# A change to a kernel

A Trainium2 kernel in raw Bass for eight cores. Each change is traced through the code before it is run; then its result is given, and at the end why.

## The inputs

From the reference program:

~~~python
D_MODEL = 1024
BATCH = 16
SEQ = 2048
DEPTH = 2
D_MIX = D_MODEL
HEAD_DIM = 64
ATTN_WIDTH = D_MIX // 2
N_ATTN_HEADS = ATTN_WIDTH // HEAD_DIM
GCONV_WIDTH = D_MIX // 4
CCONV_WIDTH = D_MIX - ATTN_WIDTH - GCONV_WIDTH
DILATED_PAIRS = ((128, 1), (512, 4), (2048, 16))
ATTN_BLOCK = 128
GCONV_K = 3
CCONV_K = 31
D_FF = 11 * D_MODEL // 4
IN_SPLITS = (ATTN_WIDTH, ATTN_WIDTH, ATTN_WIDTH,
             GCONV_WIDTH, GCONV_WIDTH, GCONV_WIDTH,
             CCONV_WIDTH, CCONV_WIDTH)
D_IN = sum(IN_SPLITS)
RMS_EPS = 1e-6
LN_EPS = 1e-5
kernel_name = "hybrid_dilated_attn_gconv_conformer_macaron"
def setup_inputs(seed: int = 0) -> dict:
    key = jax.random.key(seed)
    ks = jax.random.split(key, 20)
    f32 = jnp.float32
    def nrm(k, shape, fan_in):
        return jax.random.normal(k, shape, f32) * (fan_in ** -0.5)
    def gain(k, shape):
        return 1.0 + 0.01 * jax.random.normal(k, shape, f32)
    return {
        "x": jax.random.normal(ks[0], (BATCH, SEQ, D_MODEL), f32),
        "w_in": nrm(ks[1], (DEPTH, D_MODEL, D_IN), D_MODEL),
        "w_out": nrm(ks[2], (DEPTH, D_MIX, D_MODEL), D_MIX),
        "gconv_w": nrm(ks[3], (DEPTH, GCONV_K, GCONV_WIDTH), GCONV_K),
        "cconv_w": nrm(ks[4], (DEPTH, CCONV_K, CCONV_WIDTH), CCONV_K),
        "cconv_b": 0.01 * jax.random.normal(ks[5], (DEPTH, CCONV_WIDTH), f32),
        "cln_g": gain(ks[6], (DEPTH, CCONV_WIDTH)),
        "cln_b": 0.01 * jax.random.normal(ks[7], (DEPTH, CCONV_WIDTH), f32),
        "ffn1_wg": nrm(ks[8], (DEPTH, D_MODEL, D_FF), D_MODEL),
        "ffn1_wu": nrm(ks[9], (DEPTH, D_MODEL, D_FF), D_MODEL),
        "ffn1_wd": nrm(ks[10], (DEPTH, D_FF, D_MODEL), D_FF),
        "ffn2_wg": nrm(ks[11], (DEPTH, D_MODEL, D_FF), D_MODEL),
        "ffn2_wu": nrm(ks[12], (DEPTH, D_MODEL, D_FF), D_MODEL),
        "ffn2_wd": nrm(ks[13], (DEPTH, D_FF, D_MODEL), D_FF),
        "norm_ffn1": gain(ks[14], (DEPTH, D_MODEL)),
        "norm_mix": gain(ks[15], (DEPTH, D_MODEL)),
        "norm_ffn2": gain(ks[16], (DEPTH, D_MODEL)),
        "norm_final": gain(ks[17], (D_MODEL,)),
    }
~~~

## The kernel

This version passes the check below. Parts that the changes do not touch are left out, as marked.

~~~python
import contextlib
import numpy as np
import concourse.bass as bass
import concourse.mybir as mybir
from concourse.bass_utils import run_bass_kernel_spmd
F32 = mybir.dt.float32
BF16 = mybir.dt.bfloat16
ALU = mybir.AluOpType
AF = mybir.ActivationFunctionType
D = 1024
S = 2048
DFF = 2816
DIN = 2816
NCH = 8
NFC = 22
NT = 4
TS = 512
N_CORES = 8
SEQ_PER_CORE = 2
PL = 100
# ... lines 21 to 26 left out
class Prog:
# ... lines 28 to 33 left out
    def op(self, eng, fn, reads=(), writes=(), dma_key=None, nd=1):
        o = _Op()
        o.idx = len(self.ops)
        o.eng = eng
        o.fn = fn
        o.is_dma = dma_key is not None
        o.key = dma_key
        o.signal = False
        o.sigidx = 0
        o.count = 0
        deps = set()
        for s in reads:
            w = self.last_writer.get(s)
            if w is not None:
                deps.add(w)
        for s in writes:
            w = self.last_writer.get(s)
            if w is not None:
                deps.add(w)
            for r in self.readers.get(s, ()):
                deps.add(r)
        for s in reads:
            self.readers.setdefault(s, []).append(o.idx)
        for s in writes:
            self.readers[s] = []
            self.last_writer[s] = o.idx
        deps.discard(o.idx)
        if o.is_dma:
            c = self.dma_counts.get(dma_key, 0) + nd
            self.dma_counts[dma_key] = c
            o.count = c
        o.deps = deps
        self.ops.append(o)
        return o.idx
# ... lines 68 to 75 left out
    def emit(self, nc, final_wait_ops=()):
# ... lines 77 to 87 left out
        with contextlib.ExitStack() as st:
            sems = {e: st.enter_context(nc.semaphore("s_" + e)) for e in COMPUTE}
            dsems = {k: st.enter_context(nc.semaphore("d_" + str(k))) for k in self.dma_counts}
# ... lines 91 to 94 left out
            def run_stream(ename, eobj):
                waited = {}
                for o in streams.get(ename, []):
                    need = {}
                    for d in o.deps:
                        do = ops[d]
                        if do.is_dma:
                            sem, val, k = dsems[do.key], 16 * do.count, ("d", do.key)
                        else:
                            if self._skip(do, ename):
                                continue
                            sem, val, k = sems[do.eng], do.sigidx, ("c", do.eng)
                        if need.get(k, (None, 0))[1] < val:
                            need[k] = (sem, val)
                    for k, (sem, val) in need.items():
                        if waited.get(k, 0) >= val:
                            continue
                        waited[k] = val
                        eobj.wait_ge(sem, val)
                    ins = o.fn(eobj)
# ... lines 115 to 117 left out
                    elif o.signal:
                        ins.then_inc(sems[o.eng], 1)
# ... lines 120 to 124 left out
            def _(e):
                run_stream("sp", e)
            @block.tensor
            def _(e):
                run_stream("pe", e)
            @block.scalar
            def _(e):
                run_stream("act", e)
            @block.vector
            def _(e):
                run_stream("dve", e)
            @block.gpsimd
            def _(e):
                run_stream("pool", e)
def build_program(nseq, layers):
# ... lines 140 to 155 left out
    K = 1024
    ABYTES = 172 * K
    H_o, R_o, Y_o, SB0 = 64 * K, 96 * K, 96 * K, 128 * K
    with contextlib.ExitStack() as st:
        sb = lambda n, s, d: st.enter_context(nc.sbuf_tensor(n, s, d))
        A = sb("A", [128, ABYTES // 2], BF16)
        WS = [sb("WS%d" % i, [128, 8, 128], F32) for i in range(NWS)]
        WB = [sb("WB%d" % i, [128, 8, 128], BF16) for i in range(NWB)]
        PAR = sb("PAR", [128, NPAR], F32)
        BIASB = sb("BIASB", [128, 12, 256], BF16)
        HALO = sb("HALO", [128, 4], BF16)
        IDF = sb("IDF", [128, 160], F32)
        IDB = sb("IDB", [128, 128], BF16)
        ONEB = sb("ONEB", [128, 128], BF16)
        ONEF = sb("ONEF", [128, 128], F32)
# ... lines 171 to 176 stand in the diff
        def rb(off, n):
            return A[:, off // 2: off // 2 + n]
        def rf(off, n):
            return A[:, off // 2: off // 2 + 2 * n].bitcast(F32)
        def ps(b):
            return ["P%d" % b]
        X = rf(0, NT * NCH * TS).rearrange("p (n c t) -> p n c t", n=NT, c=NCH)
        H = rb(H_o, NT * NCH * TS).rearrange("p (n c t) -> p n c t", n=NT, c=NCH)
        def xs(c, tt, n=1):
            return rg((tt * NCH + c) * 2 * K, 2 * K * n)
        def hs_(c, tt, n=1):
            return rg(H_o + (tt * NCH + c) * K, K * n)
        def tsl(tt):
            return slice(tt * TS, (tt + 1) * TS)
# ... lines 191 to 197 left out
        def emission(P, plan):
            cnt = {"sg": 0, "zb": 0, "e": 0, "pt": 0, "ev": 0, "fb": 0, "cb": 0}
            def nxt(k, n):
                v = cnt[k] % n
                cnt[k] += 1
                return v
            P.op("sp", lambda e: e.dma_start(out=PAR[:], in_=par_d), writes=["PAR"], dma_key="cPAR")
            P.op("sp", lambda e: e.dma_start(out=IDF[:], in_=ident_d), writes=["IDF"], dma_key="cIDF")
# ... lines 206 to 211 stand in the diff
                i = q
                P.op("sp", lambda e, q=q, i=i: e.dma_start(
                    out=WS[i][:].rearrange("p a b -> p (a b)"), in_=mask_d[:, q * 1024:(q + 1) * 1024]),
                    writes=["WS%d" % i], dma_key="WS%d" % i)
                P.op("pool", lambda e, q=q, i=i: e.tensor_copy(
                    out=BIASB[:, q * 4:(q + 1) * 4, :],
                    in_=WS[i][:].rearrange("p a b -> p (a b)").rearrange("p (t c) -> p t c", t=4)),
                    reads=["WS%d" % i], writes=["BIASB"])
            def wload(n):
                src, nk = plan[n]
# ... lines 222 to 236 left out
            bg = []
            def bg_step(n=1):
                for _ in range(n):
                    if bg:
                        bg.pop(0)()
            def bg_drain():
                bg_step(len(bg))
            def norm_tiles(gcol0, tiles, final=None, folds="dve"):
# ... lines 245 to 264 left out
                def scale(tt, c, si):
                    dst = H[:, tt, c, :] if final is None else X[:, tt, c, :]
# ... lines 267 to 280 left out
                nop = lambda: None
                return (a["q"] + a["f"] + b["q"][0:2] + a["t"] + [b["q"][2]] + a["r"] + [b["q"][3], a["s"][0], b["f"][0], a["s"][1], b["f"][1],
                        a["s"][2], b["f"][2], a["s"][3], b["f"][3]] + a["s"][4:] + [nop, nop] + b["t"] + [nop, nop] + b["r"] + b["s"])
            def ffn(l, which, gcol0, after, early):
                Wg, Wu, Wd = wg_d[which][l], wu_d[which][l], wd_d[which][l]
                for half in range(2):
# ... lines 287 to 289 left out
                    for fc in range(NFC):
                        jg = wtile(Wg[fc], 8)
# ... lines 292 to 316 left out
                    for dc in range(NCH):
                        js = [wtile(Wd[dc, :, 0:8, :], 8), wtile(Wd[dc, :, 8:16, :], 8), wtile(Wd[dc, :, 16:22, :], 6)]
                        for tl, tt in enumerate(tiles):
                            by = 4 + nxt("ev", 2)
                            for pc_ in range(3):
# ... lines 322 to 329 left out
                                for fc in fcs:
                                    areads += rg(R_o + (fc * 1024 + tl * TS) * 2, TS * 2)
                                P.op("pe", mmd, reads=["WB%d" % js[pc_]] + areads, writes=ps(by))
                            P.op("dve", lambda e, by=by, dc=dc, tt=tt: e.scalar_tensor_tensor(
                                out=X[:, tt, dc, :], in0=PS[by], scalar=0.5, in1=X[:, tt, dc, :],
# ... lines 335 to 341 stand in the diff
                    for c in range(NCH):
                        i = e.matmul(PS[b], lhsT=WB[j][:, c, :], rhs=H[:, tt, c, :], start=(c == 0), stop=(c == NCH - 1))
                    return i
                P.op("pe", mm, reads=["WB%d" % j] + hs_(0, tt, NCH), writes=ps(b))
            def yoff(yc, tt):
                return Y_o + (yc * S + tt * TS) * 2
            CT_o = 96 * K
            GDG_o = 100 * K
            U_o = (101 * K, 105 * K)
            GT_o = (116 * K, 118 * K)
            GB_o = (109 * K, 170 * K)
            DGC_o = (144 * K, 146 * K)
            V_o = (128 * K, 136 * K)
            UR_o = (148 * K, 32 * K)
            URW = 2080
            V = [rf(o, S) for o in V_o]
            UR = [rb(o, 4 * URW).rearrange("p (g x) -> p g x", g=4) for o in UR_o]
            def gconv_setup(l, j, ct_o=CT_o, gdg_o=GDG_o, gx_o=GT_o, gb_o=GB_o):
                pc = l * PL + 24 + j * 3
                DG = rb(gdg_o, 3 * 128).rearrange("p (k m) -> p k m", k=3)
                P.op("pool", lambda e: e.memset(HALO[:, 2 * j:2 * j + 2], 0.0), writes=["HALO%d" % j])
                P.op("dve", lambda e: e.tensor_tensor(
                    out=DG, in0=IDF[:, 0:128].unsqueeze(1).to_broadcast([128, 3, 128]),
                    in1=PAR[:, pc:pc + 3].unsqueeze(2).to_broadcast([128, 3, 128]), op=ALU.mult),
# ... lines 366 to 384 left out
                def conv(tt, b):
                    go = gb_o[tt % len(gb_o)]
                    to = ct_o + (tt % 2) * 2 * K
                    T = rb(to, TS + 2)
                    def cv(e):
                        for k in range(3):
                            i = e.matmul(PS[b], lhsT=DG[:, k, :], rhs=T[:, k:k + TS], start=(k == 0), stop=(k == 2))
                        return i
                    P.op("pe", cv, reads=rg(gdg_o, 768) + rg(to, 2 * TS + 4), writes=ps(b))
                    yo = yoff(4 + j, tt)
                    P.op("dve", lambda e: e.tensor_tensor(out=rb(yo, TS), in0=PS[b], in1=rf(go, TS), op=ALU.mult),
                         reads=ps(b) + rg(go, 2 * K), writes=rg(yo, TS * 2))
                return x, c, g, conv
            def cconv_setup(l, j):
                pc = l * PL + 30 + j * 32
                pb = l * PL + 94 + j
                DG = rb(DGC_o[j], 1024).rearrange("p (a m) -> p a m", m=32)
                P.op("dve", lambda e: e.tensor_tensor(
                    out=DG, in0=IDF[:, 128:160].unsqueeze(1).to_broadcast([128, 32, 32]),
                    in1=PAR[:, pc:pc + 32].unsqueeze(2).to_broadcast([128, 32, 32]), op=ALU.mult),
                    reads=["IDF", "PAR"], writes=rg(DGC_o[j], 2 * K))
                U = rb(U_o[j], S)
                def gate(tt, jw, b):
                    go = GT_o[tt % 2]
                    zproj(jw, tt, b)
                    P.op("act", lambda e: e.activation(out=rf(go, TS), in_=PS[b], func=AF.Tanh, scale=0.5),
                         reads=ps(b), writes=rg(go, 2 * K))
                def val(tt, jw, b):
                    go = GT_o[tt % 2]
                    zproj(jw, tt, b)
# ... lines 415 to 432 stand in the diff
                            for g in range(4):
                                i = e.matmul(PS[b][32 * g:32 * g + 32, :], lhsT=DG[:, g * 8 + q, :],
# ... lines 435 to 450 stand in the diff
                    mr, rr = rg(MEAN_o + tt * 2 * K, 2 * K), rg(RSC_o + tt * 2 * K, 2 * K)
                    P.op("pool", lambda e: e.tensor_tensor(out=MEAN[:, tsl(tt)], in0=V[0][:, tsl(tt)], in1=V[1][:, tsl(tt)], op=ALU.add),
                         reads=vr[0] + vr[1], writes=mr)
                    so = [SQV_o + (2 * (tt % 2) + j) * 2 * K for j in range(2)]
                    for j in range(2):
                        P.op("act", lambda e, j=j: e.activation(out=rf(so[j], TS), in_=V[j][:, tsl(tt)], func=AF.Square),
                             reads=vr[j], writes=rg(so[j], 2 * K))
                    P.op("pool", lambda e: e.tensor_tensor(out=RSC[:, tsl(tt)], in0=rf(so[0], TS), in1=rf(so[1], TS), op=ALU.add),
                         reads=rg(so[0], 2 * K) + rg(so[1], 2 * K), writes=rr)
                def stats(tt):
                    mr, rr = rg(MEAN_o + tt * 2 * K, 2 * K), rg(RSC_o + tt * 2 * K, 2 * K)
                    for b, src, sr in ((4, MEAN, mr), (5, RSC, rr)):
                        P.op("pe", lambda e, b=b, src=src: e.matmul(PS[b], lhsT=ONEF[:], rhs=src[:, tsl(tt)], start=True, stop=True),
                             reads=sr + ["ONEF"], writes=ps(b))
                def moments(tt):
                    mr, rr = rg(MEAN_o + tt * 2 * K, 2 * K), rg(RSC_o + tt * 2 * K, 2 * K)
                    mo = SQV_o + (tt % 2) * 4 * K
                    P.op("dve", lambda e: e.tensor_scalar(out=MEAN[:, tsl(tt)], in0=PS[4], scalar1=1.0 / 256, scalar2=None, op0=ALU.mult),
                         reads=ps(4), writes=mr)
                    P.op("act", lambda e: e.activation(out=rf(mo, TS), in_=MEAN[:, tsl(tt)], func=AF.Square),
                         reads=mr, writes=rg(mo, 2 * K))
                    P.op("dve", lambda e: e.scalar_tensor_tensor(out=RSC[:, tsl(tt)], in0=PS[5], scalar=1.0 / 256, in1=rf(mo, TS),
                                                                 op0=ALU.mult, op1=ALU.subtract),
                         reads=ps(5) + rg(mo, 2 * K), writes=rr)
                def rs():
                    r = rg(RSC_o, 8 * K)
                    P.op("act", lambda e: e.activation(out=RSC, in_=RSC, func=AF.Ln, scale=1.0, bias=EPS[:, 1:2]), reads=r + ["EPS"], writes=r)
                    P.op("act", lambda e: e.activation(out=RSC, in_=RSC, func=AF.Exp, scale=-0.5), reads=r, writes=r)
                def apply(h, j):
                    t = slice(h * 1024, (h + 1) * 1024)
                    no = NRM_o[(2 * h + j) % 2]
                    NR = rf(no, 1024)
                    nr = rg(no, 4 * K)
                    P.op("dve", lambda e: e.tensor_tensor(out=NR, in0=V[j][:, t], in1=MEAN[:, t], op=ALU.subtract),
                         reads=rg(V_o[j] + h * 4 * K, 4 * K) + rg(MEAN_o + h * 4 * K, 4 * K), writes=nr)
                    P.op("dve", lambda e: e.tensor_tensor(out=NR, in0=NR, in1=RSC[:, t], op=ALU.mult),
                         reads=nr + rg(RSC_o + h * 4 * K, 4 * K), writes=nr)
                    yo = yoff(6 + j, 2 * h)
                    P.op("act", lambda e: e.activation(out=rb(yo, 1024), in_=NR, func=AF.Silu, bias=PAR[:, pbb + j:pbb + j + 1],
                                                       scale=PAR[:, pg + j:pg + j + 1]),
# ... lines 491 to 504 stand in the diff
                r, b = i // nb, i % nb
                if dil == 1:
                    return view[:, b * 128:(b + n) * 128]
                return view.rearrange("p (m r) -> p r m", r=dil)[:, r, b * 128:(b + n) * 128]
# ... lines 509 to 514 stand in the diff
                res = []
                state = {}
                def group(which, tt):
# ... lines 518 to 530 stand in the diff
                return res
# ... lines 532 to 538 stand in the diff
                def trs(e):
                    for k in range(8):
                        i = e.transpose(out=psb[:, k * 128:(k + 1) * 128], in_=tokset(VT, o, half * 8 + k), identity=IDB[:])
                    return i
                rd = rg(vo + half * 2 * K, 2 * K) if o == 0 else rg(vo, 4 * K)
                P.op("pe", trs, reads=rd + ["IDB"], writes=ps(b))
                P.op("act", lambda e: e.copy(out=VOB[slot].rearrange("p b (x f) -> p b x f", f=64)[:, :, 0:4:3, :],
                                             in_=psb.rearrange("p (b a f) -> p b a f", a=2, f=64)),
                     reads=ps(b), writes=rg(VO_o + 4 * K * slot, 4 * K))
            def attention(l, projs, fillers, late):
                units = []
                for t in range(4):
                    units.append((2, t, [(4 * t + j, 128) for j in range(4)], True))
                for r in range(4):
                    for p in range(2):
                        units.append((1, r, [(4 * r + 2 * p, 256), (4 * r + 2 * p + 1, 256 if p == 0 else 128)], p == 1))
# ... lines 555 to 601 stand in the diff
                    o, quad, blocks, last = units[u]
                    g0 = 6 * hp + 2 * (2 - o)
# ... lines 604 to 620 stand in the diff
                        for pi in sorted({st_[1] for st_ in steps}):
                            rd += rg(PT_o + 2 * K * pi, 2 * K)
                        for sl in sorted({(g0 + st_[0] // 8) % 4 for st_ in steps}):
                            rd += rg(VO_o + 4 * K * sl, 4 * K)
                        P.op("pe", f, reads=rd, writes=ps(4 + a))
                    if not last:
                        return
                    for a in range(2):
                        src = PS[4 + a]
                        sl = rg(ND_o[a], 8 * K)
                        if o == 2:
                            dst = ND[a].rearrange("p (m r) -> p r m", r=16)[:, 4 * quad:4 * quad + 4, :]
                            src = src.rearrange("p (r m) -> p r m", r=4)
                            P.op("dve", lambda e, dst=dst, src=src: e.tensor_copy(out=dst, in_=src), reads=ps(4 + a), writes=sl)
                            continue
                        if o == 1:
                            dst = ND[a].rearrange("p (m r) -> p r m", r=4)[:, quad, :]
                        else:
                            dst = ND[a][:, tsl(quad)]
# ... lines 640 to 644 left out
                def finish(hp, quad):
# ... lines 646 to 650 left out
                    def ln(a):
                        dst, src = (R_[0:64, :], ND[0][64:128, t]) if a == 0 else (R_[64:128, :], ND[1][0:64, t])
                        P.op("act", lambda e: e.activation(out=dst, in_=src, func=AF.Ln), reads=nr[a], writes=rr)
                    def ex():
                        P.op("act", lambda e: e.activation(out=R_, in_=R_, func=AF.Exp, scale=-1.0), reads=rr, writes=rr)
                    def mul():
                        for a in range(2):
                            rows = slice(64 * a, 64 * a + 64)
# ... lines 659 to 665 stand in the diff
                scores(1)
                for n in range(80):
                    hp, u = n // 20, n % 20
                    values(n)
                    while u == 19 and fin:
                        fin.pop(0)()
# ... lines 672 to 675 left out
                    for _ in range(nfill.get(u, 0)):
                        if fillers:
                            fillers.pop(0)()
                    if u in side and hp + side[u][0] < 4:
                        transposes(hp + side[u][0], side[u][1])
                    for fn in late.get(n, ()):
                        fn()
            def mixer(l, after):
                Win = w_in_d[l]
                for tt in (2, 3):
# ... lines 686 to 714 stand in the diff
                    cc[j][0](2, wts[j][0], zb())
                    if j == 0:
                        gconv(0, cb())
                    bg_step(2)
                    cc[j][1](2, wts[j][1], zb())
                    if j == 0:
# ... lines 721 to 761 stand in the diff
                    if k == 0 and tt > 0:
                        st1["f"][3](tt - 1, 6 + nxt("fb", 2))
# ... lines 764 to 773 stand in the diff
                        jw = wtile(Wout[dc], 8)
                        for tt in (2 * half, 2 * half + 1):
                            b = nxt("zb", 4)
                            def mm(e, jw=jw, b=b, tt=tt):
                                for yc in range(NCH):
                                    i = e.matmul(PS[b], lhsT=WB[jw][:, yc, :], rhs=rb(yoff(yc, tt), TS),
# ... lines 780 to 791 left out
                bg_drain()
# ... lines 793 to 800 left out
            def program():
                order = [(s, l, k) for s in range(nseq) for l in layers for k in range(3)]
                goff = (0, 8, 16)
                def tail(s, tiles, nexts):
                    steps = norm_tiles(2 * PL, tiles, final=lambda tt: store_x(s, tt))
# ... lines 806 to 815 left out
                for n, (s, l, k) in enumerate(order):
                    if n + 1 < len(order) and order[n + 1][0] == s:
                        _, l2, k2 = order[n + 1]
# ... lines 819 to 833 left out
        _, plan = emission(Prog(), [])
        P = Prog()
        finals, _ = emission(P, plan)
        P.emit(nc, final_wait_ops=finals)
# ... lines 838 to 863 left out
    for tid in range(12):
# ... lines 865 to 878 left out
def kernel(**inputs):
    x = np.asarray(inputs["x"], np.float32)
    nb = x.shape[0]
# ... lines 882 to 892 left out
~~~

## The check

Each version is built for the chip and then run in the instruction-level simulator with its race detector on. The run must end, and the outputs must be finite and agree with the reference within bounds. A version can fail by a data race, a semaphore race, a deadlock, NaN or inf, wrong values, a read of memory that it has not written, or a refusal by the build. The simulator fills memory that was never written with NaN and refuses most reads of bytes that still belong to an earlier tile.

## Change 1, to the kernel above

~~~diff
--- before.py
+++ after.py
@@ -171,6 +171,7 @@
         EPS = sb("EPS", [128, 2], F32)
         PSUM = st.enter_context(nc.psum_tensor("psum", [128, 8, TS], F32))
         PS = [PSUM[:, i, :] for i in range(8)]
+        us_d = [nc.dram_tensor("ushift%d" % j, [128, 2080], BF16, kind="Internal").ap() for j in range(2)]
         xsp_d = nc.dram_tensor("xspill", [2, 128, NCH, TS], F32, kind="Internal").ap()
         def rg(off, nbytes):
             return ["R%d" % g for g in range(off // 1024, (off + nbytes - 1) // 1024 + 1)]
@@ -206,6 +207,10 @@
             P.op("pool", lambda e: e.tensor_copy(out=IDB[:], in_=IDF[:, 0:128]), reads=["IDF"], writes=["IDB"])
             P.op("pool", lambda e: e.memset(ONEB[:], 1.0), writes=["ONEB"])
             P.op("pool", lambda e: e.memset(ONEF[:], 1.0), writes=["ONEF"])
+            P.op("pool", lambda e: e.memset(rb(128 * K, 32), 0.0), writes=rg(128 * K, 64))
+            for j in range(2):
+                P.op("sp", lambda e, j=j: e.dma_start(out=us_d[j][:, 0:31], in_=rb(128 * K, 31)), reads=rg(128 * K, 62),
+                     writes=["US%d_0" % j], dma_key="US%d_0" % j)
             P.op("pool", lambda e: e.memset(EPS[:, 0:1], RMS_EPS), writes=["EPS"])
             P.op("pool", lambda e: e.memset(EPS[:, 1:2], LN_EPS), writes=["EPS"])
             for q in range(3):
@@ -335,7 +340,7 @@
                                 op0=ALU.mult, op1=ALU.add),
                                 reads=ps(by) + xs(dc, tt), writes=xs(dc, tt))
                             if dc > 0 or tl > 0:
-                                bg_step(2)
+                                bg_step(3)
                     bg_drain()
             def zproj(j, tt, b):
                 def mm(e):
@@ -415,18 +420,17 @@
                     P.op("dve", lambda e: e.scalar_tensor_tensor(out=U[:, tsl(tt)], in0=rf(go, TS), scalar=1.0, in1=PS[b],
                                                                  op0=ALU.add, op1=ALU.mult),
                          reads=ps(b) + rg(go, 2 * K), writes=rg(U_o[j] + tt * K, K))
-                def pads():
-                    P.op("pool", lambda e: e.memset(UR[j][:, :, 0:32], 0.0),
-                         writes=rg(UR_o[j], 8 * URW) + ["UR%d_%d" % (j, t) for t in range(NT)])
-                def shift(tt):
+                def shift(h):
+                    ur = ["UR%d_%d" % (j, h)]
+                    P.op("sp", lambda e: e.dma_start(out=us_d[j][:, 31 + h * 1024:31 + (h + 1) * 1024], in_=U[:, h * 1024:(h + 1) * 1024]),
+                         reads=rg(U_o[j] + 2 * h * K, 2 * K), writes=["US%d_%d" % (j, h)], dma_key="US%d_%d" % (j, h))
+                    lo, hi = (0, 1052) if h == 0 else (1052, 2076)
                     def f(e):
-                        r = []
-                        for d in range(4):
-                            for g in range(4):
-                                r.append(e.dma_start(out=UR[j][32 * d:32 * d + 32, g, 31 - d + tt * TS:31 - d + (tt + 1) * TS],
-                                                     in_=U[32 * g:32 * g + 32, tsl(tt)]))
-                        return r
-                    P.op("sp", f, reads=rg(U_o[j] + tt * K, K), writes=["UR%d_%d" % (j, tt)], dma_key="UR%d_%d" % (j, tt), nd=16)
+                        return [e.dma_start(out=UR[j][:, g, lo:hi],
+                                            in_=bass.AP(us_d[j].tensor, 32 * g * URW + lo, [[1, 4], [URW, 32], [1, hi - lo]]))
+                                for g in range(4)]
+                    P.op("sp", f, reads=["US%d_0" % j, "US%d_%d" % (j, h)], writes=ur + (rg(UR_o[j], 8 * URW) if h == 0 else []),
+                         dma_key="UR%d_%d" % (j, h), nd=4)
                 def conv(tt, b):
                     def cv(e):
                         for q in range(8):
@@ -435,16 +439,16 @@
                                              rhs=UR[j][:, g, tt * TS + 4 * q:tt * TS + 4 * q + TS],
                                              start=(q == 0), stop=(q == 7), skip_group_check=True)
                         return i
-                    P.op("pe", cv, reads=rg(DGC_o[j], 2 * K) + rg(UR_o[j], 8 * URW) + ["UR%d_%d" % (j, t) for t in range(tt + 1)],
+                    P.op("pe", cv, reads=rg(DGC_o[j], 2 * K) + rg(UR_o[j], 8 * URW) + ["UR%d_%d" % (j, t) for t in range(tt // 2 + 1)],
                          writes=ps(b))
                     P.op("act", lambda e: e.activation(out=V[j][:, tsl(tt)], in_=PS[b], func=AF.Identity,
                                                        bias=PAR[:, pb:pb + 1], scale=1.0),
                          reads=ps(b) + ["PAR"], writes=rg(V_o[j] + tt * 2 * K, 2 * K))
-                return gate, val, pads, shift, conv
+                return gate, val, shift, conv
             def cconv_ln(l):
                 pg = l * PL + 96
                 pbb = l * PL + 98
-                MEAN_o, RSC_o, SQV_o, NRM_o = 32 * K, 40 * K, 148 * K, (101 * K, 105 * K)
+                MEAN_o, RSC_o, SQV_o, NRM_o = 48 * K, 56 * K, 148 * K, (101 * K, 105 * K)
                 MEAN, RSC = rf(MEAN_o, S), rf(RSC_o, S)
                 def sums(tt):
                     vr = [rg(V_o[j] + tt * 2 * K, 2 * K) for j in range(2)]
@@ -491,14 +495,13 @@
                          reads=nr + ["PAR"], writes=rg(yo, 2 * K))
                 return sums, stats, moments, rs, apply
             DILS = (1, 4, 16)
-            QKV_o = (49 * K, 32 * K)
-            RC_o = 44 * K
+            QKV_o = (32 * K, 48 * K)
+            RC_o = 168 * K
             ND_o = (128 * K, 136 * K)
             VO_o, PT_o = 144 * K, 160 * K
             ND = [rf(o, S) for o in ND_o]
-            RC = rf(RC_o, 1024)
             VOB = [rb(VO_o + 4 * K * i, 2048).rearrange("p (b w) -> p b w", w=256) for i in range(4)]
-            PT = [rb(PT_o + 2 * K * i, 1024).rearrange("p (a w) -> p a w", a=2) for i in range(4)]
+            PT = [rb(PT_o + 2 * K * i, 1024).rearrange("p (k w) -> p k w", k=2) for i in range(4)]
             def tokset(view, o, i, n=1):
                 dil = DILS[o]
                 nb = 16 // dil
@@ -509,6 +512,10 @@
             def vones():
                 for i in range(4):
                     P.op("pool", lambda e, i=i: e.memset(VOB[i][:, :, 64:192], 1.0), writes=rg(VO_o + 4 * K * i, 4 * K))
+            def qzeros(i):
+                for a in range(2):
+                    P.op("pool", lambda e, a=a: e.memset(rb(QKV_o[i] + 4 * K * a, S)[64 - 64 * a:128 - 64 * a, :], 0.0),
+                         writes=rg(QKV_o[i] + 4 * K * a, 4 * K))
             def projections(l, hp):
                 Win = w_in_d[l]
                 base = QKV_o[hp % 2]
@@ -518,13 +525,19 @@
                     if tt == 0:
                         state["w"] = wtile(Win[4 * which + hp], 8)
                     b = 6 + nxt("fb", 2)
-                    off = base + which * 4 * K
-                    dst = rb(off, S)[:, tsl(tt)]
+                    off = base + (0, 8 * K, 12 * K)[which]
                     zproj(state["w"], tt, b)
-                    if tt % 2 == 0:
-                        P.op("act", lambda e: e.copy(out=dst, in_=PS[b]), reads=ps(b), writes=rg(off + tt * K, K))
-                    else:
-                        P.op("dve", lambda e: e.tensor_copy(out=dst, in_=PS[b]), reads=ps(b), writes=rg(off + tt * K, K))
+                    eng = "act" if tt % 2 == 0 else "dve"
+                    for a in range(2 if which == 0 else 1):
+                        if which == 0:
+                            rows = slice(64 * a, 64 * a + 64)
+                            dst, src, wr = rb(off + 4 * K * a, S)[rows, tsl(tt)], PS[b][rows, :], rg(off + 4 * K * a + tt * K, K)
+                        else:
+                            dst, src, wr = rb(off, S)[:, tsl(tt)], PS[b], rg(off + tt * K, K)
+                        if eng == "act":
+                            P.op("act", lambda e, dst=dst, src=src: e.copy(out=dst, in_=src), reads=ps(b), writes=wr)
+                        else:
+                            P.op("dve", lambda e, dst=dst, src=src: e.tensor_copy(out=dst, in_=src), reads=ps(b), writes=wr)
                 for which in (2, 1, 0):
                     for tt in range(NT):
                         res.append(lambda which=which, tt=tt: group(which, tt))
@@ -532,7 +545,7 @@
             def transposes(hp, g):
                 o, half = 2 - g // 2, g % 2
                 slot = (6 * hp + g) % 4
-                vo = QKV_o[hp % 2] + 8 * K
+                vo = QKV_o[hp % 2] + 12 * K
                 VT = rb(vo, S)
                 b = 6 + nxt("fb", 2)
                 psb = PS[b].bitcast(BF16)
@@ -555,47 +568,37 @@
                 for t in range(8):
                     units.append((0, t // 2, [(2 * t, 256), (2 * t + 1, 256 if t < 7 else 128)], t % 2 == 1))
                 fin = []
-                def krd(off, o, blocks):
+                def krd(off, o, blocks, m=1):
                     if o == 0:
                         lo, hi = blocks[0][0], min(16, blocks[-1][0] + 2)
-                        return rg(off + lo * 256, (hi - lo) * 256)
-                    return rg(off, 4 * K)
+                        return [x for a in range(m) for x in rg(off + a * 4 * K + lo * 256, (hi - lo) * 256)]
+                    return rg(off, 4 * K * m)
                 def scores(n):
                     hp, u = n // 20, n % 20
                     base = QKV_o[hp % 2]
-                    QT, KT = rb(base, S), rb(base + 4 * K, S)
+                    QZ, KT = rb(base, 2 * S).rearrange("p (a s) -> p a s", a=2), rb(base + 8 * K, S)
                     o, quad, blocks, _ = units[u]
                     sb_ = 2 * (n % 2)
                     pi = n % 4
-                    wid = sum(w for _, w in blocks)
+                    nb = 16 // DILS[o]
+                    tid = 2 * hp + 4 - 2 * o
                     def f(e):
-                        c0 = 0
+                        for k in range(2):
+                            if o == 2:
+                                bias = BIASB[:, tid:tid + 2, 0:128].unsqueeze(2).to_broadcast([128, 2, 2, 128])
+                            else:
+                                bias = BIASB[:, tid:tid + 2, :]
+                            e.matmul(PS[sb_ + k], lhsT=IDB[:], rhs=bias, start=True, stop=False, skip_group_check=True)
                         for m, (i, w) in enumerate(blocks):
-                            for a in range(2):
-                                rows = slice(a * 64, (a + 1) * 64)
-                                e.matmul(PS[sb_ + a][:, c0:c0 + w], lhsT=tokset(KT[rows, :], o, i),
-                                         rhs=tokset(QT[rows, :], o, i, w // 128), start=(m == 0), stop=False,
-                                         skip_group_check=True)
-                            c0 += w
-                        for a in range(2):
-                            tid = 2 * hp + a + 4 - 2 * o
-                            if o == 2:
-                                ins = e.matmul(PS[sb_ + a], lhsT=IDB[:],
-                                               rhs=BIASB[:, tid, 0:128].unsqueeze(1).to_broadcast([128, 4, 128]),
-                                               start=False, stop=True, skip_group_check=True)
-                            elif wid == 512:
-                                ins = e.matmul(PS[sb_ + a], lhsT=IDB[:],
-                                               rhs=BIASB[:, tid, :].unsqueeze(1).to_broadcast([128, 2, 256]),
-                                               start=False, stop=True, skip_group_check=True)
-                            else:
-                                for (c0, w) in ((0, 256), (256, 128)):
-                                    ins = e.matmul(PS[sb_ + a][:, c0:c0 + w], lhsT=IDB[:], rhs=BIASB[:, tid, 0:w],
-                                                   start=False, stop=True, skip_group_check=True)
+                            k, c0 = (m // 2, 128 * (m % 2)) if o == 2 else (m, 0)
+                            r, b = i // nb, i % nb
+                            q = QZ if o == 0 else QZ.rearrange("p a (m r) -> p a r m", r=DILS[o])[:, :, r, :]
+                            ins = e.matmul(PS[sb_ + k].rearrange("p (a q) -> p a q", a=2)[:, :, c0:c0 + w], lhsT=tokset(KT, o, i),
+                                           rhs=q[:, :, b * 128:b * 128 + w], start=False, stop=True, skip_group_check=True)
                         return ins
-                    P.op("pe", f, reads=krd(base, o, blocks) + krd(base + 4 * K, o, blocks) + ["IDB", "BIASB"],
+                    P.op("pe", f, reads=krd(base, o, blocks, 2) + krd(base + 8 * K, o, blocks) + ["IDB", "BIASB"],
                          writes=ps(sb_) + ps(sb_ + 1))
-                    P.op("act", lambda e: e.activation(out=PT[pi][:, :, 0:wid], in_=PSUM[:, sb_:sb_ + 2, 0:wid],
-                                                       func=AF.Exp, scale=0.125),
+                    P.op("act", lambda e: e.activation(out=PT[pi], in_=PSUM[:, sb_:sb_ + 2, :], func=AF.Exp, scale=0.125),
                          reads=ps(sb_) + ps(sb_ + 1), writes=rg(PT_o + 2 * K * pi, 2 * K))
                 def values(n):
                     hp, u = n // 20, n % 20
@@ -604,17 +607,16 @@
                     for a in range(2):
                         steps = []
                         if o == 0 and quad > 0 and blocks[0][0] % 4 == 0:
-                            steps.append((blocks[0][0] - 1, (n - 1) % 4, 384, 128, 0))
-                        c0 = 0
-                        for (i, w) in blocks:
+                            steps.append((blocks[0][0] - 1, (n - 1) % 4, 1, 128, 128, 0))
+                        for m, (i, w) in enumerate(blocks):
+                            k, c0 = (m // 2, 128 * (m % 2)) if o == 2 else (m, 0)
                             wv = w if not (o == 0 and i % 4 == 3) else 128
-                            steps.append((i, n % 4, c0, wv, (i % 4) * 128))
-                            c0 += w
+                            steps.append((i, n % 4, k, c0, wv, (i % 4) * 128))
                         first = blocks[0][0] % 4 == 0
                         def f(e, a=a, steps=steps, first=first):
-                            for m, (i, pi, c0, w, d0) in enumerate(steps):
+                            for m, (i, pi, k, c0, w, d0) in enumerate(steps):
                                 ins = e.matmul(PS[4 + a][:, d0:d0 + w], lhsT=VOB[(g0 + i // 8) % 4][:, i % 8, a * 128:(a + 1) * 128],
-                                               rhs=PT[pi][:, a, c0:c0 + w], start=(first and m == 0), stop=(m == len(steps) - 1),
+                                               rhs=PT[pi][:, k, a * 256 + c0:a * 256 + c0 + w], start=(first and m == 0), stop=(m == len(steps) - 1),
                                                skip_group_check=True)
                             return ins
                         rd = []
@@ -659,7 +661,7 @@
                             P.op("dve", lambda e, rows=rows, a=a: e.tensor_tensor(out=Yv[rows, :], in0=ND[a][rows, t], in1=R_[rows, :],
                                                                                   op=ALU.mult),
                                  reads=nr[a] + rr, writes=yw)
-                    return [lambda: (ln(0), ln(1)), lambda: (ex(), mul())]
+                    return [lambda: (ln(0), ln(1), ex()), mul]
                 nfill = {19: 2, 0: 1, 1: 1, 2: 1, 3: 1, 5: 1, 7: 1, 9: 1, 11: 1, 13: 1, 15: 1}
                 side = {1: (0, 2), 4: (0, 3), 8: (0, 4), 10: (0, 5), 12: (1, 0), 14: (1, 1)}
                 scores(0)
@@ -686,29 +688,28 @@
                     P.op("sp", lambda e, tt=tt: e.dma_start(out=xsp_d[tt - 2], in_=X[:, tt, :, :]),
                          reads=xs(0, tt, NCH), writes=["DX%d" % tt], dma_key="XS%d" % tt)
                 def reload(tt):
-                    P.op("sp", lambda e: e.dma_start(out=X[:, tt, :, :], in_=xsp_d[tt - 2]),
+                    P.op("act", lambda e: e.dma_start(out=X[:, tt, :, :], in_=xsp_d[tt - 2]),
                          reads=["DX%d" % tt], writes=xs(0, tt, NCH), dma_key="XR%d" % tt)
-                bg.extend(norm_tiles(l * PL + 8, [2, 3], folds="pool"))
+                bg.extend(norm_tiles(l * PL + 8, [2, 3], folds="dve"))
                 cc = [cconv_setup(l, j) for j in range(2)]
                 gx, gc, gb, gconv = gconv_setup(l, 0)
                 zb = lambda: nxt("zb", 4)
                 cb = lambda: 4 + nxt("cb", 2)
-                def pair(j, tts, extra=()):
-                    gate, val, pads, shift, conv = cc[j]
+                def pair(j):
+                    gate, val, shift, conv = cc[j]
                     jg, jv = wtile(Win[20 + j], 8), wtile(Win[18 + j], 8)
-                    for tt in tts:
-                        gate(tt, jg, zb())
-                        bg_step(2)
-                    for tt in tts:
-                        val(tt, jv, zb())
-                        bg_step(2)
-                pair(0, (0, 1))
-                pair(1, (0, 1))
+                    for fn, jw in ((gate, jg), (val, jv)):
+                        for tt in (0, 1):
+                            fn(tt, jw, zb())
+                            bg_step(2)
+                pair(0)
+                pair(1)
                 jx, jc, jb = wtile(Win[16], 8), wtile(Win[14], 8), wtile(Win[12], 8)
                 for fn, jw in ((gx, jx), (gc, jc), (gb, jb)):
                     for tt in (0, 1):
                         fn(tt, jw, zb())
                         bg_step(2)
+                cc[0][2](0)
                 wts = []
                 for j in range(2):
                     wts.append((wtile(Win[20 + j], 8), wtile(Win[18 + j], 8)))
@@ -721,41 +722,36 @@
                         gconv(1, cb())
                     bg_step(2)
                 bg_drain()
+                cc[1][2](0)
                 for j in range(2):
-                    cc[j][2]()
-                    for tt in range(3):
-                        cc[j][3](tt)
-                for j in range(2):
+                    cc[j][3](0, cb())
                     cc[j][0](3, wts[j][0], zb())
                     cc[j][1](3, wts[j][1], zb())
-                    cc[j][3](3)
+                    cc[j][2](1)
                 jx, jc, jb = wtile(Win[16], 8), wtile(Win[14], 8), wtile(Win[12], 8)
-                order = [(gx, jx, 2), (gx, jx, 3), (gc, jc, 2), (gc, jc, 3), (gb, jb, 2), (gb, jb, 3)]
-                convs = [(0, 0), (0, 1), (0, 2), (1, 0), (1, 1), (0, 3), (1, 2), (1, 3)]
-                for n, (j, tt) in enumerate(convs):
-                    cc[j][4](tt, cb())
-                    if n in (0, 1, 2, 3, 4, 6):
-                        fn, jw, t2 = order.pop(0)
-                        fn(t2, jw, zb())
-                gconv(2, zb())
-                gconv(3, zb())
                 sums, stats, moments, rs, apply = cconv_ln(l)
-                nop = lambda: None
-                bg.extend([lambda: sums(0), lambda: sums(1), nop, lambda: stats(0), lambda: (moments(0), sums(2)), lambda: stats(1),
-                           lambda: (moments(1), sums(3)), nop, lambda: stats(2), lambda: moments(2), lambda: stats(3), lambda: moments(3),
-                           rs] + [lambda h=h, j=j: apply(h, j) for h in range(2) for j in range(2)] + [vones])
+                conv = lambda j, tt: (lambda: cc[j][3](tt, cb()))
+                for fn in [conv(0, 1), lambda: gx(2, jx, zb()), conv(1, 1), lambda: sums(0), lambda: gx(3, jx, zb()),
+                           lambda: gc(2, jc, zb()), lambda: gc(3, jc, zb()), conv(0, 2), lambda: gb(2, jb, zb()), conv(1, 2),
+                           lambda: sums(1), lambda: gb(3, jb, zb()), conv(0, 3), lambda: gconv(2, zb()), conv(1, 3), lambda: sums(2),
+                           lambda: gconv(3, zb())]:
+                    fn()
+                qzeros(0)
                 projs = [projections(l, hp) for hp in range(4)]
-                for fn in projs[0]:
+                steps = [lambda: stats(0), lambda: (moments(0), sums(3)), lambda: stats(1), lambda: moments(1), lambda: stats(2),
+                         lambda: moments(2), lambda: stats(3), lambda: (moments(3), rs()), None, lambda: apply(0, 0), lambda: apply(0, 1),
+                         lambda: apply(1, 0)]
+                for fn, step in zip(projs[0], steps):
                     fn()
-                    bg_step(2)
-                bg_drain()
-                transposes(0, 0)
-                transposes(0, 1)
+                    if step is not None:
+                        step()
+                apply(1, 1)
+                qzeros(1)
                 fillers = projs[1] + projs[2] + projs[3]
                 st1 = {}
                 def g1(k, tt):
                     if k == 0 and tt == 0:
-                        st1["f"] = gconv_setup(l, 1, 49 * K, 61 * K, (53 * K, 55 * K), (57 * K, 59 * K))
+                        st1["f"] = gconv_setup(l, 1, 32 * K, 44 * K, (36 * K, 38 * K), (40 * K, 42 * K))
                     if tt == 0:
                         st1[k] = wtile(Win[(17, 15, 13)[k]], 8)
                     st1["f"][k](tt, st1[k], 6 + nxt("fb", 2))
@@ -764,10 +760,13 @@
                 for tt in range(NT):
                     for k in range(3):
                         fillers.append(lambda k=k, tt=tt: g1(k, tt))
+                vones()
+                transposes(0, 0)
+                transposes(0, 1)
                 for _ in range(2):
                     fillers.pop(0)()
-                attention(l, projs, fillers, {76: [lambda: st1["f"][3](3, 6 + nxt("fb", 2))], 77: [lambda: reload(3)]})
-                reload(2)
+                attention(l, projs, fillers, {76: [lambda: st1["f"][3](3, 6 + nxt("fb", 2))], 78: [lambda: reload(2)]})
+                reload(3)
                 Wout = w_out_d[l]
                 for half in range(2):
                     for dc in range(NCH):
~~~

### Trace

1. Hunks in order.
 - `us_d`: two internal DRAM tensors [128, 2080] bf16.
 - Preamble: pool zeroes 64 bytes at 128K; two DMAs put 31 zero columns into `us_d`, under `US%d_0`.
 - ffn: `bg_step(3)` replaces `bg_step(2)`.
 - cconv: `pads` goes; `shift` now takes a half h, goes through DRAM and fills `UR` with 4 DMAs; conv reads `UR%d_0` and, for tt 2 and 3, also `UR%d_1`.
 - `cconv_ln`: `MEAN_o`, `RSC_o` move to 48K, 56K; `SQV_o` stays 148K.
 - Attention layout: QKV at 32K and 48K, Q in two zero-padded 4K copies, K at +8K, V at +12K, `RC_o` 168K, PT indexed by k.
 - `qzeros`, projections, transposes: follow that layout.
 - scores and values: bias matmul first, both heads in one matmul, banks 0 to 3 and 4, 5.
 - finish steps regrouped; reloads move to the act queue and a new order.
 - mixer: convs, gates, `sums` and projections interleaved anew.
 - g1 buffers move to 32K through 44K.

2. Preamble and `us_d` columns. The memset writes R128 and the DMA reads R128, so the pool wait exists. The pad covers columns 0 to 30. shift(0) writes 31 to 1054, shift(1) writes 1055 to 2078. Column 2079 stays unwritten. The replica read takes source column lo + d + x with d up to 3: for h=0 the last is 1051 + 3 = 1054; for h=1 it is 2075 + 3 = 2078. No unwritten column is read. h=1 begins at 1052, so it needs columns of h=0, and `reads=["US%d_0" % j, "US%d_%d" % (j, h)]` covers both.

3. Is the replica the same function? Before, UR[32d+p, g, 31-d+t] held U[32g+p, t]. Now it holds us[32g+p, x+d] = U[32g+p, x+d-31]. These agree. The source AP is [4, 32, n] against a [128, n] destination, the same 128·n elements; whether the builder accepts the differing dims is not printed. The destination takes partitions from dim 0 only, as the Trainium skill's SBUF page requires; the irregular steps are all on the DRAM side.

4. Does conv wait for enough columns? conv reads tt·512 + 4q for 512 columns. tt=0 ends at 540. tt=1 ends at 512 + 28 + 512 = 1052, exactly the h=0 range. tt=3 ends at 2076, the h=1 end. `range(tt // 2 + 1)` gives {0}, {0}, {0,1}, {0,1}. The waits match the columns.

5. Semaphore counts. `US0_0` carries the pad DMA (wait 16) and then shift(0) (wait 32). The second has a write-after-write dependence on the first, so the two are never in flight together. `UR0_h` counts 4 per use and the next use waits on conv readers. Each threshold is complete before it can be met.

6. The h=1 replica declares `ur + (rg(...) if h == 0 else [])`, that is only `UR0_1`, not R148 upward. Its own start is safe against earlier users, since sp already waited for them at h=0. The open question is a later writer of that region which does not wait for `UR0_1`. Extents: `UR_o = (148 * K, 32 * K)`, with 4·2080·2 = 16640 bytes each, so UR[0] is 148K to 164.25K and UR[1] is 32K to 48.25K.

7. Mixer order by hand. After `cc[1][2](0)`:
 - j=0: conv(0,0), gate 3, val 3, shift(1) of j=0.
 - j=1: conv(1,0), gate, val, shift(1) of j=1.
 - List: conv(0,1), gx(2), conv(1,1), **sums(0)**, gx(3), gc(2), gc(3), conv(0,2), gb(2), conv(1,2), sums(1), gb(3), conv(0,3), gconv(2), conv(1,3), sums(2), gconv(3).

 So sums(0) runs before conv(0,2), conv(0,3), conv(1,2) and conv(1,3).

8. What sums(0) writes: `so = [SQV_o + (2 * (tt % 2) + j) * 2 * K ...]` gives 148K and 150K, 2K each, by the act Squares. UR[0], g=0 occupies 148K to 148K+4160. Byte 2048 is column 1024, so the second Square lands on columns 1024 to 2047 of g=0. Replica h=1 writes columns 1052 to 2075 there, bytes 2104 to 4151. The overlap is bytes 2104 to 4095 on all partitions.

9. Is that pair ordered? The Square writes R150 and R151. Their last writer is the h=0 replica (the h=1 one did not name them); their readers are conv(0,0) and conv(0,1). Both convs read only `UR0_0`. V[0] and V[1] at tt 0 come from conv(0,0) and conv(1,0), again h=0 only. Between shift(1) and sums(0) PE runs gate, val, gx and those convs; none names `UR0_1`. Weight DMAs issued later on sp have other semaphores, and no wait of act or PE before the Square reaches one that was issued behind this replica. The first wait on `d_UR0_1` is in conv(0,2), after the Square in program order, and nothing makes act wait on it. Two writes to the same SBUF bytes are unordered.

10. A second place. sums(0) also has pool write MEAN tt=0 at 48K to 50K. UR[1], g=3 starts at 32K + 12480, so 48K is byte 3904 of that row, column 1952. The replica `UR1_1` writes columns up to 2075 there, and the pool add waits on conv(1,0) and conv(1,1). The bytes overlap here too.

11. Were the timing kind, conv(0,2) would still be wrong. It reads g=0 columns 1024 to 1563 after the Square has written fp32 squares over them (R148 to R151 now make it wait for the Square). conv(1,3) reads g=3 columns 1952 upward, under MEAN. Squares read as bf16 would give wrong or non-finite convolutions, but that follows the race.

12. Rest, briefly.
 - scores: `start=True` bias covers all 512 columns of each bank, then K·Q matmuls accumulate. The bits are set for every column, so this holds. For tail blocks of width 128 the rest holds bias only and is finite.
 - Q zero halves: a=0 zeroes rows 64:128, a=1 rows 0:64, and projections fill the others. qzeros(0) waits for all UR[1] conv readers, including conv(1,3), by R32 to R39.
 - values index `k, a * 256 + c0` matches `PSUM[:, sb_:sb_ + 2, :]` with heads in halves; the carried block uses k=1, c0=128, the second 128 columns of block m=1. It agrees.
 - reload(2) covers 32K to 48K while hp=3 sits at 48K to 64K; reload(3) comes after attention. Both declare `xs`.
 - The lines that use `RC_o` in `finish` are left out, so its extent is not judged.

13. Weighing. The unordered pair in step 9 exists on every schedule the printed dependences allow and in the first mixer, so the race detector should meet it before outputs are compared. The overwritten UR columns of step 11 are certain too but show later as values. A refusal of the reshaped DMA is possible only through unseen builder behaviour. Forecast: a data race between the h=1 replica DMA and the sums writes.

Verdict before the run: it fails with a data race (chance of passing: 3 in 100).

### Result

The version failed with a data race.

~~~text
RaceCondition: Single-core race (core 0)
WRITE(A) without proper synchronization with prior op WRITE(A) that updates d_UR0_1 to 16, but this WRITE only waited on d_UR0_1 >= 0. The prior op is SDMA packets on HWDGE queue of SP (qSPDynamicHW) engines 0,1,2,3 (#178 on engine 0).
Prior Instruction I-540 :  SP DMACopy out=[dt.bfloat16@A_set+76828:[[88064, 128], [1, 1], [1, 1024]]] in=[dt.bfloat16@ushift0_set+1052:[[1, 4], [2080, 32], [1, 1024]]] queue=qSPDynamicHW mode=Copy oob_is_err=True cce_op=AluOpType.bypass single_packet=False ant_dge_precooked=False  update:S[d_UR0_1]+=16
Current Instruction I-34405 : ACT Activation out=[dt.float32@A_set+38400:[[44032, 128], [1, 512]]] in=[dt.float32@A_set+34816:[[44032, 128], [1, 512]], 0, 1, 0] func=ActivationFunctionType.Square  update:S[s_act]++1
~~~

## Trying a fix

Steps 8 and 9: element 76828 is replica h=1's start, g=0 column 1052; 38400 is the second Square's 150K. The wait lacks `d_UR0_1`, yet ordering alone would corrupt conv(0,2). Steps 10 and 11 find the MEAN overlap. `sums` needs storage outside both `UR` buffers.

~~~diff
--- before.py
+++ after.py
@@ -449,5 +449,5 @@
                 pg = l * PL + 96
                 pbb = l * PL + 98
-                MEAN_o, RSC_o, SQV_o, NRM_o = 48 * K, 56 * K, 148 * K, (101 * K, 105 * K)
+                MEAN_o, RSC_o, SQV_o, NRM_o = 101 * K, 56 * K, 120 * K, (148 * K, 152 * K)
                 MEAN, RSC = rf(MEAN_o, S), rf(RSC_o, S)
                 def sums(tt):
~~~

Squares take 120K to 128K, empty until apply writes Y there. MEAN takes 101K to 109K, the U buffers, whose shift readers it awaits; NRM takes 148K to 156K after UR[0]'s last conv and before vones. RSC stays clear of UR[1]. No space is added. Left-out norm scratch near 148K, live while the earlier `shift(0)` is issued, or a second fault in attention remains possible, but a pass is more likely. Chance of passing: 79 in 100.

The patched version failed with a data race.

~~~text
RaceCondition: Serialization hazard (Pool instruction with Q7 core 4 writing SBUF partitions 64-79 then Pool instruction with Q7 core 0 writing SBUF partitions 64-79): the earlier instruction is Pool instruction #181 and engine Pool is only synchronized with Pool instructions through #176 when the current instruction issues; two Q7 cores both reading, or both writing, the same 16 SBUF partitions at the same time can corrupt data and hang the Pool engine (seen on trn2 hardware). Make the Pool engine wait for the earlier instruction's completion before it issues the current one.
Earlier instruction:
I-46013 :  PL TensorTensor out=[dt.float32@A_set+15360:[[44032, 128], [1, 512]]] in=[dt.float32@A_set+30720:[[44032, 128], [1, 512]], dt.float32@A_set+31232:[[44032, 128], [1, 512]]] op=AluOpType.add  update:S[s_pool]++1
Current instruction:
[cut]
~~~

### A second try, on top of the first

The first race is gone: the run passes I-34405 and reaches I-46013, so another fault that it hid now shows. The earlier add reads elements 30720 and 31232, 120K and 122K, and writes 15360, 60K: RSC in `sums(2)`, cores counted from partition 0, so core 4 owns 64-79. The current instruction is cut. Core 0 writing 64-79 means an output starting at 64; `qzeros(0)` with a=0 is the next printed match, added by the change. Its 32K bytes share no key with 60K, hence no wait. The next full-height Pool op could meet that memset in reverse, and `qzeros(1)` repeats the pattern. A repair must keep outputs that start at partition 64 off Pool or fence both sides. Moving both calls' memsets to DVE covers all cases, and their keys stay declared.

~~~diff
--- before.py
+++ after.py
@@ -515,5 +515,5 @@
             def qzeros(i):
                 for a in range(2):
-                    P.op("pool", lambda e, a=a: e.memset(rb(QKV_o[i] + 4 * K * a, S)[64 - 64 * a:128 - 64 * a, :], 0.0),
+                    P.op("dve", lambda e, a=a: e.memset(rb(QKV_o[i] + 4 * K * a, S)[64 - 64 * a:128 - 64 * a, :], 0.0),
                          writes=rg(QKV_o[i] + 4 * K * a, 4 * K))
             def projections(l, hp):
~~~

DVE has no Q7 cores, and no printed Pool op then starts at partition 64. The memsets still wait for the readers of their `rg` keys. Projection copies write the other halves, and scores wait for copies on act or DVE that follow the memsets. No space or DMA count changes; DVE's signal count is assigned by `emit`. The remaining risk is a third fault later in attention or the reloads, not yet reached by any run. Chance of passing: 77 in 100.

The patched version passed the check.

The pass bears out both repairs together: `sums` keeps its early place beside the convs, and every `UR` byte stays intact until its readers finish. The patch cures both faults; it gives up only Pool's role in `qzeros`, whose memsets now take places in DVE's order. The second message cut its current instruction, so that it was a `qzeros` memset is inferred from the code; the pass, after only those memsets left Pool, bears it out. The first forecast's norm scratch near 148K was a guess at left-out lines. The `MEAN` move and `qzeros(1)` were not tested alone, and the patched version was not run on a chip.

## Why change 1 failed

The deciding rule of the first fault is the code's: `op` orders accesses only through declared names. The h=1 replica declares only `UR0_1`, the Squares declare R148 to R151, and `sums(0)` now comes before any conv that reads `UR0_1`. In the kernel before the change, `sums(0)` sat in `bg` behind all eight convs: its Squares waited for `conv(0, 3)`, which reads every `UR0` name, and its `MEAN` add waited in the same way for `conv(1, 3)`, which reads every `UR1` name.

The second fault has its own rule. A Pool compute instruction counts its Q7 cores from the operand's start partition, so a full-height output and one that starts at partition 64 give the same 16 partitions to different cores. The Trainium skill's GPSIMD page says that consecutive Pool instructions are no barrier between cores. Before the change there was no `qzeros`, and the printed Pool operands all began at partition 0.

A chip is exposed to both. Besides the race, the Square overwrites columns 1024 to 2047 that `conv(0, 2)` and `conv(0, 3)` still read (not run), and the hazard of two cores on the same partitions is real on trn2.

The trace in hindsight. Steps 7 to 9 decided the first fault, and they hold. Step 10's second overlap stands in the failing code, though no message showed it; the patched version lacks it, with `MEAN_o` at 101K. Step 11's overwritten columns follow from the code but were not run; they are gone too. The builds settle step 3's doubt: the replica DMA with source `[[1, 4], [2080, 32], [1, 1024]]` was accepted. Step 12 checked which bytes `qzeros` clears and whose reads it awaits, but not which Q7 cores serve a half-height operand, and the second fault lay there. Step 12 left `RC_o`'s extent unjudged because the lines of `finish` that use it are left out.

To carry over. When work that reuses a buffer's bytes as scratch is moved ahead of that buffer's last readers, compare the byte ranges and check that every DMA still filling the buffer declares the region names the scratch writer depends on. Ordering the two writes is not enough while later readers still need the overwritten bytes; the scratch then needs other bytes or its later place. When a Pool instruction gets an operand that starts above partition 0, check which cores its Pool neighbours use on those partitions.
